# A change to a kernel

A Trainium2 kernel in raw Bass. Each change is traced through the code before it is run; then its result is given, and at the end why.

## The inputs

From the reference program:

~~~python
D_MODEL = 1024
BATCH = 1
SEQ = 512
DEPTH = 2
N_MIXERS = 2
POOL_WINDOWS = (2, 4, 8, 16)
N_POOL_GROUPS = len(POOL_WINDOWS)
POOL_GROUP_DIM = D_MODEL // N_POOL_GROUPS
HEAD_DIM = 64
N_HEADS = D_MODEL // HEAD_DIM
DIL_CONFIGS = ((128, 1), (512, 4), (2048, 16))
N_DIL_GROUPS = len(DIL_CONFIGS)
ATTN_WIDTH = N_HEADS * HEAD_DIM
QKV_WIDTH = N_DIL_GROUPS * 3 * ATTN_WIDTH
D_FF = 2816
MACARON_WEIGHT = 0.5
ALPHA = (2.0 * DEPTH) ** 0.25
BETA = (8.0 * DEPTH) ** -0.25
LN_EPS = 1e-5
MASK_VALUE = -1e30
N_A = DEPTH // 2
N_B = DEPTH - N_A
N_META = 16
A_EXPAND = 128
A_HEADS = D_MODEL // A_EXPAND
A_DV = D_MODEL // A_HEADS
A_CHUNK = 64
B_HEADS = 16
B_HDIM = D_MODEL // B_HEADS
Q_BLOCK = 128
FG_BIAS_INIT = 2.0
D_FF_2 = ((8 * D_MODEL // 3 + 63) // 64) * 64
CONV_W = 3
EPS = 1e-6
_drawn_inputs = setup_inputs
def setup_inputs(seed=0):
    out = dict(first_inputs(seed))
    for name, value in second_inputs(seed + 1).items():
        if name != "x":
            out[name + "_2"] = value
    return out
def setup_inputs(seed=0):
    import zlib
    import numpy as np
    out = dict(_drawn_inputs(seed))
    spreads = {}
    factors = {}
    for name, (base, spread) in spreads.items():
        noise = np.random.default_rng([zlib.crc32(name.encode()), seed]).standard_normal(out[name].shape)
        drawn = base * np.exp(spread * noise) if base else spread * noise
        out[name] = jnp.asarray(drawn.astype(out[name].dtype))
    for name, factor in factors.items():
        out[name] = (out[name] * factor).astype(out[name].dtype)
    return out
~~~

## The kernel

This version passes the check below. Parts that the changes do not touch are left out, as marked.

~~~python
from contextlib import ExitStack
import numpy as np
import concourse.bass as bass
from concourse import mybir
F32 = mybir.dt.float32
F32R = mybir.dt.float32r
ACT = mybir.ActivationFunctionType
ALU = mybir.AluOpType
AX_X = mybir.AxisListType.X
P = 128
D = 1024
KD = D // P
S = 512
# ... lines 14 to 17 left out
KF = FF // P
# ... lines 19 to 30 stand in the diff
HD = 64
DIL = ((64, 1), (64, 4), (64, 16))
R4 = 4
NI = S // R4
# ... lines 35 to 40 left out
NEAR_AT = {1: 0, 3: T - P, 2: 2 * T - 4 * P, 4: 3 * T - 6 * P}
# ... lines 42 to 55 left out
PARAM, N_PARAM = param_columns()
# ... lines 57 to 72 left out
        count = np.minimum(t + w // 2, S) - np.maximum(t - w // 2, 0)
        c[:, C_POOL + g * S:C_POOL + (g + 1) * S] = 1.0 / count
    i = np.arange(P)[:, None]
    steps = np.abs(i - np.arange(NI)[None, :])
# ... lines 77 to 84 left out
        first = query // R4 < (80 if odd else 48)
# ... lines 86 to 99 left out
        u0=0,
# ... lines 101 to 104 left out
        x0=0,
        n0=0,
# ... lines 107 to 113 left out
        a0=0,
        i0=0,
        s0=0,
        y0=0,
    )
    def add(kind, counts={}, **more):
        lead = stages[-1].get("lead", 0) if stages else 0
        held = [st["halved"] for st in stages if "halved" in st][-1:] or [0]
        stages.append(dict(kind=kind, led=max(0, lead - AHEAD), held=held[0], **at, **more))
        for key, n in counts.items():
            at[key + "0"] += n
    def down(kind, units, chunks, lead, **more):
        halved = LATE[len(chunks)]
        sums = dict(q=1 + 2 * (KD + halved), p=KD + halved) if kind == "project" else \
            dict(j=1 + KD + halved, w=KD + halved)
        add(kind, dict(u=units, t=KD, z=halved, e=halved * len(chunks), **sums, **more.pop("counts")),
            chunks=chunks, halved=halved, lead=lead, **more)
    def project(source, src0, chunks, coef, l, j, lead, early=0):
        scaled = (l, j) != (1, 2)
        down("project", len(chunks) * KD, chunks, lead, counts=dict(n=1, x=2 * KD * scaled), source=source,
             src0=src0, coef=coef, l=l, j=j, scaled=scaled, tok=S, early=early)
    def inputs(*outs):
        return dict(i=1, s=2 * KD, y=2 * KD, x=2 * KD) if outs else {}
# ... lines 137 to 146 left out
    ffn1(0, 0, lead=4)
# ... lines 148 to 150 left out
    ffn1(0, 2, lead=4)
    ffn1(1, 0, lead=4)
    add("attend1", dict(u=9 * KD, t=9 * KD))
    project("att", 0, (KD,), 1.0, 1, 1, lead=4, early=RING)
    ffn1(1, 2, lead=2)
    outs = ("norm00",)
# ... lines 157 to 166 left out
STAGES, UNITS = plan()
# ... lines 168 to 215 left out
        both, down = w["ffn_w_up_2"][l], w["ffn_w_down_2"][l]
# ... lines 217 to 234 left out
def build(nc, wstream, xT, metaT, params, consts, out):
    with ExitStack() as ctx:
# ... lines 237 to 244 left out
        def sem(name):
            return ctx.enter_context(nc.semaphore(name))
# ... lines 247 to 250 left out
        res = at("res", [P, KD, T])
        x_hi = at("x_hi", [P, KD, T], F32R)
        x_lo_at = top[0]
        x_lo = at("x_lo", [P, KD, T], F32R)
        par = at("par", [P, N_PARAM])
        ident = at("ident", [P, P])
        mean_w = at("mean_w", [P, P])
# ... lines 258 to 260 left out
        scaled = at("scaled", [P, 2 * 3 * 2 * KD])
        mixer0 = top[0]
        sums = at("sums", [P, 2, T])
        rstd = at("rstd", [P, T])
        pair = at("pair", [P, 2, T])
# ... lines 266 to 284 left out
        bias = at("bias", [P, 4, S])
# ... lines 286 to 290 left out
        mix = at("mix", [P, KD, T], offset=x_lo_at)
# ... lines 292 to 337 left out
        ps = ctx.enter_context(nc.psum_tensor("ps", [P, 8, 512], F32))
# ... lines 339 to 353 left out
        s_stat = sem("s_stat")
        s_var = sem("s_var")
# ... lines 356 to 363 stand in the diff
        s_eps = sem("s_eps")
# ... lines 365 to 371 left out
        s_root1 = sem("s_root1")
# ... lines 373 to 378 stand in the diff
        s_zero = sem("s_zero")
# ... lines 380 to 391 left out
        def psv(slot, tok=S):
# ... lines 393 to 395 left out
        def sbv(ap, tok=S):
# ... lines 397 to 403 left out
        def half_cols(tok, h):
            c0, n = half_of(tok, h)
            return slice(c0, c0 + n)
        def half_bank(slot, tok, h):
            return ps[:, 2 * slot + h, 0:half_of(tok, h)[1]]
        def beside(st, k, tile=None, split=None):
            two = (3, 6) if st["kind"] == "project2" else (2, 5)
            tiles, units = ({-1: (0, 1), two[0]: (2,), two[1]: (3,)},) * 2 \
# ... lines 412 to 420 left out
        def own_units(st):
            n = len(st["chunks"])
            return range(st["u0"] + n * (KD - st["halved"]) + ahead_of(st),
                         st["u0"] + n * KD + (st["lead"] > 0 and n * st["halved"] < RING))
        def early_bank(st, n):
            return n if st["tok"] == S else 2 * n
# ... lines 427 to 438 stand in the diff
            return scaled[:, PARAM[name] + k:PARAM[name] + k + 1]
# ... lines 440 to 443 left out
        def past(eng, s, n):
            if not (isinstance(n, int) and n < 1):
                eng.wait_ge(s, n)
# ... lines 447 to 510 left out
        def _(pe):
# ... lines 512 to 519 left out
            def unit(u, slot, tile_slot, tok, src, k0, kn, first=True, last=True, ready=None, between=None):
                pe.wait_ge(s_lo, u + 1)
                for k in range(kn):
# ... lines 523 to 529 left out
                    if between is not None:
                        between(k)
            late, between = [], []
            def first_units(st, count, tok):
# ... lines 534 to 540 stand in the diff
                    c0, n = half_of(tok, h)
# ... lines 542 to 548 stand in the diff
                        pe.wait_ge(s_xhi, x0 + k + 1)
                    product(0, j, k, w_hi, hi, k == 0, False)
                    product(0, j, k, w_lo, hi, False, False)
# ... lines 552 to 566 stand in the diff
                    product(1, j, k, w_lo, hi, False, False)
# ... lines 568 to 594 left out
            def project(st):
                chunks, tok, halved = st["chunks"], st["tok"], st["halved"]
# ... lines 597 to 602 stand in the diff
                    pe.wait_ge(s_evac, st["t0"] + min(n - RING + 1 + (st["early"] > 0 and tok == S), full))
# ... lines 604 to 609 left out
                for h in range(2):
                    c0, width = half_of(tok, h)
                    for n in range(full, KD):
# ... lines 613 to 615 left out
                        for c, kn in enumerate(chunks):
# ... lines 617 to 619 left out
                            for k in range(kn):
# ... lines 621 to 624 left out
# ... lines 625 to 638 stand in the diff
                if st.get("outs"):
                    between.append(lambda: squares_of(st, 1, range(KD)))
            def sums_of(st, h):
                full = KD - st["halved"]
                if st["kind"] == "project":
                    if not st["n0"]:
# ... lines 645 to 652 stand in the diff
# ... lines 653 to 656 left out
                    pe.wait_ge(s_sum2, st["j0"] + 1 + full + st["halved"] * (h + 1))
# ... lines 658 to 660 left out
            def squares_of(st, h, tiles):
                for k in tiles:
                    pe.wait_ge(s_sqr, st["s0"] + KD * h + k + 1)
                    pe.matmul(ps[:, 2 + h, 0:st["tok"] // 2], mean_w[:, :], square_buffer(st, h, k),
# ... lines 665 to 671 stand in the diff
# ... lines 672 to 849 left out
                def mean_square(n, slot=2):
                    pe.wait_ge(G["sq"], n + 1)
                    for a, c0, w in halves(T):
                        m = pe.matmul(ps[:, 2 * slot + a, 0:w], mean_w[:, :], pair[:, 0, c0:c0 + w],
                                      start=True, stop=True)
                    m.then_inc(G["ms"], 1)
# ... lines 856 to 1005 left out
        def _(act):
            def split(u, slot):
                if isinstance(u, int) and u >= UNITS:
                    return
                act.wait_ge(s_load[slot], (u // RING + 1) * 16 if isinstance(u, int) else (u - slot) * 4 + 16)
                if not (isinstance(u, int) and u < RING):
                    act.wait_ge(s_unit, u - RING + 1)
                act.activation(w_hi[:, slot], raw[:, slot], ACT.Copy).then_inc(s_hi, 1)
# ... lines 1014 to 1032 left out
            def glu(st):
                def body(i):
                    for f in range(2):
# ... lines 1036 to 1042 left out
                        act.activation(pair[:, f, META:T], psv(slot), ACT.Silu).then_inc(s_silu, 1)
# ... lines 1044 to 1046 left out
                        act.activation(h_hi[:, bass.ds(k, 1), META:T].rearrange("p a t -> p (a t)"),
                                       pair[:, f, META:T], ACT.Copy).then_inc(s_hhi, 1)
# ... lines 1049 to 1086 stand in the diff
                if not st["n0"]:
# ... lines 1088 to 1096 left out
                    split(u, u % RING)
# ... lines 1098 to 1108 stand in the diff
            def pool_in(st):
# ... lines 1110 to 1152 left out
                def high(p):
                    act.wait_ge(A["att"], p + 1)
                    act.activation(att_hi[:, p, META:T], att[:, p, META:T], ACT.Copy).then_inc(A["hi"], 1)
# ... lines 1156 to 1187 left out
                def high(k, h):
                    act.wait_ge(s_h, h + 1)
                    act.activation(h_hi[:, bass.ds(k, 1), out].rearrange("p a t -> p (a t)"), pair[:, 1, out],
                                   ACT.Copy).then_inc(s_hhi, 1)
# ... lines 1192 to 1214 left out
            def project2(st):
# ... lines 1216 to 1227 left out
                def late_tile(q):
                    act.wait_ge(s_unit, st["u0"] + len(chunks) * (full + q + 1))
                    take(full + q, 1, full + m + q)
# ... lines 1231 to 1238 left out
                for q in range(m):
                    act.wait_ge(s_ua, st["e0"] + len(chunks) * (q + 1))
                    take(full + q, 0, full + q)
                roots(tok, (0, s_rst, 2 * st["v0"] + 1, 0, s_root1, 4 * st["v0"]))
                other = (1, s_rst, 2 * st["v0"] + 2, 1, s_root1, 4 * st["v0"] + 2)
                if not st["outs"]:
                    beside(st, -1, late_tile, split)
                    for k in range(KD):
                        beside(st, k, late_tile, split)
# ... lines 1248 to 1266 stand in the diff
                    act.activation(rstd[:, half_cols(tok, h)], ps[:, bank, 0:tok // 2], ACT.Ln, bias=eps[:, 0:1])\
                        .then_inc(s_step, 1)
                for h, _, _, _, s_step, done in which:
                    r = rstd[:, half_cols(tok, h)]
# ... lines 1271 to 1304 stand in the diff
                        lambda p: (past(act, G["qin"], n), act.activation(sbv(g_q, T), p, ACT.Copy)),
                        lambda p: (past(act, G["c"], n), act.activation(sbv(g_b, T), p, ACT.Sigmoid)),
# ... lines 1307 to 1333 left out
                def squares(n):
                    act.wait_ge(G["oe"], 2 * n + 2)
                    past(act, G["ms"], n)
                    act.activation(pair[:, 0, :], g_o[:, :], ACT.Square).then_inc(G["sq"], 1)
                def root(n):
                    act.wait_ge(G["eps"], n + 1)
                    act.activation(g_rs[:, :], g_rs[:, :], ACT.Ln).then_inc(G["lnr"], 1)
                    act.wait_ge(G["lnr"], n + 1)
                    act.activation(g_rs[:, :], g_rs[:, :], ACT.Exp, scale=-0.5).then_inc(G["rs"], 1)
                def high(n):
                    act.wait_ge(G["og"], 2 * n + 2)
                    act.activation(h_hi[:, bass.ds(n, 1), :].rearrange("p a t -> p (a t)"), g_o[:, :], ACT.Copy)\
                        .then_inc(s_hhi, 1)
# ... lines 1347 to 1452 left out
                def high(k):
                    act.wait_ge(FX["o"], 2 * (k + 1))
                    act.activation(h_hi[:, k, :], f_o[:, k, :], ACT.Copy).then_inc(s_hhi, 1)
# ... lines 1456 to 1468 left out
        def _(dve):
# ... lines 1470 to 1495 left out
            def glu(st):
                def body(i):
                    for f in range(2):
# ... lines 1499 to 1508 left out
                        dve.tensor_tensor(h_lo[:, h, META:T].rearrange("p a t -> p (a t)"), pair[:, f, META:T],
                                          h_hi[:, h, META:T].rearrange("p a t -> p (a t)").bitcast(F32),
                                          ALU.subtract).then_inc(s_hlo, 1)
# ... lines 1512 to 1517 stand in the diff
                cleared = st["q0"] + 1
# ... lines 1519 to 1524 stand in the diff
                    if k < st["early"]:
# ... lines 1526 to 1529 left out
                    dve.wait_ge(taken, count)
                    dve.wait_ge(s_sum, cleared + 2 * before)
                    dve.tensor_tensor(sums[:, 0, c], sums[:, 0, c], z, ALU.add).then_inc(s_sum, 1)
                    dve.wait_ge(s_sq, st["p0"] + before + 1)
                    dve.tensor_tensor(sums[:, 1, c], sums[:, 1, c], pair[:, 0, c], ALU.add).then_inc(s_sum, 1)
                def late_tile(q):
                    dve.wait_ge(s_unit, st["u0"] + len(chunks) * (full + q + 1))
                    take(full + q, 1, full + m + q, s_evac, st["t0"] + full + q + 1)
                def variance(h):
                    v, r = 10 * st["n0"] + 5 * h, rstd[:, half_cols(S, h)]
                    dve.wait_ge(s_var, v + 1)
                    dve.wait_ge(s_stat, 4 * st["n0"] + 2 * h + 2)
                    dve.tensor_tensor(r, ps[:, 2 + h, 0:S // 2], pair[:, 1, half_cols(S, h)], ALU.subtract)\
# ... lines 1543 to 1578 stand in the diff
                    dve.wait_ge(s_unit, st["u0"] + len(chunks) * (k + 1))
                    take(k, None, k, s_evac, st["t0"] + k + 1)
                for u in own_units(st):
                    split(u, u % RING)
# ... lines 1583 to 1599 stand in the diff
                    w, done = POOL_WINDOWS[g], win_steps(n)
                    h = w // 2
                    dve.wait_ge(s_evac, st["t0"] + n + 1)
                    src, width, step = upad[:, n % 2, PAD - h:PAD - h + S + w - 1], S + w - 1, 1
                    while step < w:
                        width = S + w - 2 * step
                        dst = win[:, done % 2, 0:width]
                        if done:
                            dve.wait_ge(s_win, done)
                        dve.tensor_tensor(dst, src[:, 0:width], src[:, step:step + width], ALU.add).then_inc(s_win, 1)
                        src, step, done = dst, 2 * step, done + 1
# ... lines 1611 to 1617 left out
                def low(n):
                    dve.wait_ge(s_hhi, st["h0"] + n + 1)
                    dve.tensor_tensor(h_lo[:, n, META:T], pair[:, n % 2, META:T], h_hi[:, n, META:T].bitcast(F32),
                                      ALU.subtract).then_inc(s_hlo, 1)
# ... lines 1622 to 1685 left out
                def low(p):
                    dve.wait_ge(A["hi"], p + 1)
                    dve.tensor_tensor(att_lo[:, p, META:T], att[:, p, META:T], att_hi[:, p, META:T].bitcast(F32),
                                      ALU.subtract).then_inc(A["lo"], 1)
# ... lines 1690 to 1752 left out
                def low(k):
                    dve.wait_ge(s_hhi, st["h0"] + k + 1)
                    h = bass.ds(k, 1)
                    dve.tensor_tensor(h_lo[:, h, out].rearrange("p a t -> p (a t)"), pair[:, 1, out],
                                      h_hi[:, h, out].rearrange("p a t -> p (a t)").bitcast(F32),
                                      ALU.subtract).then_inc(s_hlo, 1)
# ... lines 1759 to 1781 left out
            def project2(st):
# ... lines 1783 to 1790 left out
                def late_tile(q):
                    add_square(1, full + m + q)
                def normalise(h, k):
                    c = half_cols(tok, h)
                    if k == 0:
                        dve.wait_ge(s_root1, 4 * st["v0"] + 2 * h + 2)
                    dve.scalar_tensor_tensor(out=mix[:, k, c], in0=mix[:, k, c], scalar=par_of(st["after"], k),
                                             in1=rstd[:, c], op0=ALU.mult, op1=ALU.mult).then_inc(s_mx, 1)
# ... lines 1799 to 1806 left out
                if not st["outs"]:
                    beside(st, -1, late_tile)
                    for k in range(KD):
                        normalise(0, k)
                        beside(st, k - 1, split=split)
                        beside(st, k, late_tile)
                    for k in range(KD):
# ... lines 1814 to 1859 stand in the diff
# ... lines 1860 to 1862 left out
                    for q in range(2):
                        dve.tensor_tensor(g_lb[:, q, :], l[q], g_lb[:, 2, :], ALU.subtract).then_inc(G["lb"], 1)
# ... lines 1865 to 1936 left out
                def low(n):
                    dve.wait_ge(s_hhi, st["h0"] + n + 1)
                    h = bass.ds(n, 1)
                    dve.tensor_tensor(h_lo[:, h, :].rearrange("p a t -> p (a t)"), g_o[:, :],
                                      h_hi[:, h, :].rearrange("p a t -> p (a t)").bitcast(F32),
                                      ALU.subtract).then_inc(s_hlo, 1)
# ... lines 1943 to 2105 left out
                def low(k):
                    dve.wait_ge(s_hhi, st["h0"] + k + 1)
                    dve.tensor_tensor(h_lo[:, k, :], f_o[:, k, :], h_hi[:, k, :].bitcast(F32), ALU.subtract)\
                        .then_inc(s_hlo, 1)
# ... lines 2110 to 2122 left out
            run = dict(load=load, glu=glu, project=project, pool_in=pool_in,
                       pool_group=pool_group, attend1=attend1, glu2=glu2, project2=project2,
                       renorm=renorm, hgrn=hgrn, fox_values=fox_values, fox=fox)
# ... lines 2126 to 2129 left out
        def _(pool):
            def load(st):
                for k in range(KD):
                    pool.wait_ge(s_xlo, KD + k + 1)
# ... lines 2134 to 2156 stand in the diff
                    pool.memset(upad[:, :, :], 0.0).then_inc(s_pad, 1)
                    pool.dma_start(invc[:, :, :], consts[:, C_POOL:C_POOL + 4 * S].rearrange("p (g s) -> p g s", g=4))\
                        .then_inc(s_tab, 16)
                if st["kind"] == "hgrn":
                    pool.wait_ge(s_xlo, st["x0"])
                    pool.dma_start(g_chunk[:, :], consts[:, C_CHUNK:C_CHUNK + T]).then_inc(G["tab"], 16)
                    pool.dma_start(g_keep[:, 0, :], consts[:, C_KEEP:C_KEEP + S]).then_inc(G["tab"], 16)
                if st["kind"] == "fox_values":
                    pool.wait_ge(s_xlo, st["x0"])
                    pool.dma_start(f_mask[:, :], consts[:, C_CAUSAL:C_CAUSAL + P]).then_inc(FX["tab"], 16)
                if st["kind"] == "glu2" and not st["c0"]:
# ... lines 2168 to 2173 stand in the diff
    out = np.zeros((P, N_PARAM), np.float32)
# ... lines 2175 to 2214 left out
~~~

## The check

Each version is built for the chip and then run in the instruction-level simulator with its race detector on. The run must end, and the outputs must be finite and agree with the reference within bounds. A version can fail by a data race, a semaphore race, a deadlock, NaN or inf, wrong values, a read of memory that it has not written, or a refusal by the build. The simulator fills memory that was never written with NaN and refuses most reads of bytes that still belong to an earlier tile.

## Change 1, to the kernel above

~~~diff
--- before.py
+++ after.py
@@ -19,12 +19,12 @@
 FF2 = 2752
 RING = 4
 AHEAD = 2
+SQUARES = 4
 ALPHA = 4.0 ** 0.25
 LN_EPS = 1e-5
 EPS = 1e-6
 POOL_WINDOWS = (2, 4, 8, 16)
 PAD = 8
-ON_SCALAR = (3, 7)
 LATE = {1: 4, 3: 1}
 K_CHUNKS = (8, 8, 6)
 HEADS = 16
@@ -356,8 +356,7 @@
         s_cen = sem("s_cen")
         s_nrm = sem("s_nrm")
         s_aff = sem("s_aff")
-        s_affs = sem("s_affs")
-        s_affv = sem("s_affv")
+        s_scale = sem("s_scale")
         s_xhi = sem("s_xhi")
         s_xlo = sem("s_xlo")
         s_res = sem("s_res")
@@ -373,6 +372,7 @@
         s_root2 = sem("s_root2")
         s_mx = sem("s_mx")
         s_add = sem("s_add")
+        s_addv = sem("s_addv")
         s_sqr = sem("s_sqr")
         s_sqp = sem("s_sqp")
         s_y = sem("s_y")
@@ -427,12 +427,14 @@
         def square_buffer(st, h, k):
             c = half_cols(st["tok"], h)
             if st["kind"] == "renorm":
-                return pair[:, k % 2, c]
+                return (pair[:, 0, c], pair[:, 1, c], sums[:, 0, c], sums[:, 1, c])[k % SQUARES]
             return (pair[:, 1, :], sums[:, 0, :])[k // 2 % 2][:, half_cols(st["tok"], k % 2)]
-        def square_buffers(st):
-            return 2 if st["kind"] == "renorm" else 4
+        def added_on_vector(st):
+            return range(KD - 2, KD) if st["halved"] == 1 else range(0)
         def follower(st):
             return STAGES[STAGES.index(st) + 1]
+        def mean_bank(h):
+            return 1 if h else 6
         def par_of(name, k):
             return par[:, PARAM[name] + k:PARAM[name] + k + 1]
         def scaled_of(name, k):
@@ -534,7 +536,9 @@
                 if st["t0"]:
                     pe.wait_ge(s_evac, st["t0"] - st["held"])
                     pe.wait_ge(s_za, st["z0"])
-                groups = ((0, 1), (2, 3)) if count == 4 else ((0,), (1,))
+                first, groups = (((0, 1, 2), (3,)), ((0, 1), (2, 3))) if count == 4 else (((0, 1),), ((0,), (1,)))
+                both = 3 if count == 4 else 6
+                ahead = (KD // 2 if count == 4 else 0) if between else KD
                 hi, lo = x_src
                 x0 = st["x0"] - 2 * KD
                 def product(h, j, k, w, x, start, stop):
@@ -542,7 +546,7 @@
                     bank, at0 = (2 * j + h, 0) if two_banks(tok) else (2 * j, h * n)
                     return pe.matmul(ps[:, bank, at0:at0 + n], w[:, (st["u0"] + j) % RING, k, :],
                                      x[:, k, c0:c0 + n], start=start, stop=stop)
-                for group, k, j in ((g, k, j) for g in groups for k in range(KD) for j in g):
+                for group, k, j in ((g, k, j) for g in first for k in range(KD) for j in g):
                     if k == 0:
                         pe.wait_ge(s_lo, st["u0"] + j + 1)
                     if j == 0:
@@ -552,15 +556,18 @@
                     for f in late:
                         f(j, k)
                 for k in range(KD):
+                    if k == ahead:
+                        for f in between:
+                            f()
+                        between.clear()
                     pe.wait_ge(s_xlo, x0 + k + 1)
                     for j in range(count):
                         product(0, j, k, w_hi, lo, False, k == KD - 1)
-                for f in between:
-                    f()
-                between.clear()
                 if st["t0"]:
                     pe.wait_ge(s_evac, st["t0"])
-                for group, k, j in ((g, k, j) for g in groups for k in range(KD) for j in g):
+                second = [(k, j) for k in range(both) for j in range(count)] + \
+                    [(k, j) for g in groups for k in range(both, KD) for j in g]
+                for k, j in second:
                     if j == 0:
                         pe.wait_ge(s_xlo, x0 + KD + k + 1)
                     product(1, j, k, w_hi, hi, k == 0, False)
@@ -597,6 +604,7 @@
                 src, s_in, in0 = out_source(st)
                 full = KD - halved
                 steps = squared = 0
+                square_steps = (17, 19, 21) if halved == 1 else range(18, 18 + KD)
                 for n in range(st["early"]):
                     begin(st, n, range(KD - 1, KD))
                 for n in range(st["early"], full):
@@ -625,14 +633,14 @@
                                 steps += h
                                 if h and steps == 5:
                                     sums_of(st, 0)
-                                if h and st.get("outs") and halved > 1 and steps > KD * halved - KD:
+                                if h and st.get("outs") and steps in square_steps:
                                     squares_of(st, 0, [squared])
                                     squared += 1
                             k0 += kn
                 if st.get("outs"):
                     squares_of(st, 0, range(squared, KD))
-                if st["kind"] == "project" and st["scaled"]:
-                    at1 = (0, 5) if halved == 1 else (0, 7)
+                if st.get("scaled") or st.get("outs") and halved > 1:
+                    at1 = (3, 0) if st["kind"] == "project2" else (3, 3) if halved == 1 else (3, 7)
                     late.append(lambda j, k: sums_of(st, 1) if (j, k) == at1 else None)
                 else:
                     sums_of(st, 1)
@@ -645,8 +653,8 @@
                         pe.wait_ge(s_init, 5 * 16)
                     for q in range(2):
                         pe.wait_ge(s_sum, st["q0"] + 2 * full + 2 * st["halved"] * (h + 1) + q)
-                        pe.matmul(ps[:, h + 2 * q, 0:S // 2], mean_w[:, :], sums[:, q, half_cols(S, h)],
-                                  start=True, stop=True).then_inc(s_stat, 1)
+                        pe.matmul(ps[:, 2 + h if q else mean_bank(h), 0:S // 2], mean_w[:, :],
+                                  sums[:, q, half_cols(S, h)], start=True, stop=True).then_inc(s_stat, 1)
                 else:
                     if st["halved"] == 1:
                         pe.wait_ge(s_evac, st["t0"] + 6)
@@ -665,7 +673,7 @@
                               start=k == 0, stop=k == KD - 1).then_inc(s_sqp, 1)
             def renorm(st):
                 squares_of(st, 0, range(KD))
-                late.append(lambda j, k: squares_of(st, 1, [k]) if j == 1 else None)
+                between.append(lambda: squares_of(st, 1, range(KD)))
             def pool_in(st):
                 first_units(st, RING, S)
                 for n in range(RING, KD):
@@ -1049,38 +1057,32 @@
                 body(0)
                 with act.Fori(1, KF // 2) as i:
                     body(i)
+            open_half = []
             def project(st):
                 chunks, full, m = st["chunks"], KD - st["halved"], st["halved"]
                 def square(k, h, before):
                     act.wait_ge(s_sum, st["q0"] + 1 + 2 * before)
                     c = slice(META, T) if h is None else half_cols(S, h)
                     act.activation(pair[:, 0, c], res[:, k, c], ACT.Square).then_inc(s_sq, 1)
+                def mean_square(h):
+                    act.wait_ge(s_stat, 4 * st["n0"] + 2 * h + 1)
+                    act.activation(pair[:, 1, half_cols(S, h)], ps[:, mean_bank(h), 0:S // 2], ACT.Square)\
+                        .then_inc(s_var, 1)
                 def root(h):
-                    v = 10 * st["n0"] + 5 * h
-                    act.wait_ge(s_stat, 4 * st["n0"] + 2 * h + 1)
-                    act.activation(sums[:, 0, half_cols(S, h)], ps[:, h, 0:S // 2], ACT.Copy)
-                    act.activation(pair[:, 1, half_cols(S, h)], ps[:, h, 0:S // 2], ACT.Square).then_inc(s_var, 1)
+                    v, r = 10 * st["n0"] + 5 * h, rstd[:, half_cols(S, h)]
                     act.wait_ge(s_var, v + 3)
-                    r = rstd[:, half_cols(S, h)]
                     act.activation(r, r, ACT.Ln).then_inc(s_var, 1)
                     act.wait_ge(s_var, v + 4)
                     act.activation(r, r, ACT.Exp, scale=-0.5).then_inc(s_var, 1)
                 def affine(h, k):
                     n = 2 * KD * st["n0"] + KD * h + k + 1
                     r = res[:, k, half_cols(S, h)]
-                    gain, bias = f"ln_gain{st['l']}{st['j']}", f"ln_bias{st['l']}{st['j']}"
+                    bias = par_of(f"ln_bias{st['l']}{st['j']}", k)
                     act.wait_ge(s_nrm, n)
                     if not st["scaled"]:
-                        act.activation(r, r, ACT.Identity, bias=par_of(bias, k), scale=par_of(gain, k))\
-                            .then_inc(s_aff, 1)
-                        return
-                    act.activation(x_hi[:, k, half_cols(S, h)], r, ACT.Identity, bias=par_of(bias, k),
-                                   scale=par_of(gain, k)).then_inc(s_xhi, 1)
-                    if k not in ON_SCALAR:
-                        return
-                    act.wait_ge(s_xhi, st["x0"] + KD * h + k + 1)
-                    act.activation(r, r, ACT.Identity, bias=scaled_of(bias, k), scale=scaled_of(gain, k))\
-                        .then_inc(s_affs, 1)
+                        act.activation(r, r, ACT.Identity, bias=bias).then_inc(s_aff, 1)
+                    else:
+                        act.activation(x_hi[:, k, half_cols(S, h)], r, ACT.Identity, bias=bias).then_inc(s_xhi, 1)
                 def late_tile(q):
                     act.wait_ge(s_evac, st["t0"] + full + q + 1)
                     square(full + q, 1, full + m + q)
@@ -1098,11 +1100,51 @@
                 for q in range(m):
                     act.wait_ge(s_za, st["z0"] + q + 1)
                     square(full + q, 0, full + q)
+                nxt = st["u0"] + len(chunks) * KD
+                def lead(j):
+                    if j < st["lead"]:
+                        split(nxt + j, (nxt + j) % RING)
+                mean_square(0)
                 root(0)
-                beside(st, -1, late_tile, split)
-                for k in range(KD):
-                    affine(0, k)
-                    beside(st, k, late_tile, split)
+                if not st["scaled"]:
+                    nxt_st = follower(st)
+                    for k in range(4):
+                        affine(0, k)
+                        renormed(nxt_st, 0, k)
+                    late_tile(0)
+                    lead(1)
+                    for k in range(4, KD):
+                        affine(0, k)
+                        renormed(nxt_st, 0, k)
+                    mean_square(1)
+                    def second_half(k):
+                        affine(1, k)
+                        renormed(nxt_st, 1, k)
+                    open_half.extend((lambda: root(1), second_half))
+                    return
+                if m == 1:
+                    lead(1)
+                    for k in range(3):
+                        affine(0, k)
+                    lead(2)
+                    for k in range(3, KD):
+                        affine(0, k)
+                    lead(3)
+                    late_tile(0)
+                else:
+                    lead(0)
+                    affine(0, 0)
+                    lead(1)
+                    for k in range(1, 4):
+                        affine(0, k)
+                    late_tile(0)
+                    lead(2)
+                    for k in range(4, KD):
+                        affine(0, k)
+                    lead(3)
+                    for q in range(1, m):
+                        late_tile(q)
+                mean_square(1)
                 root(1)
                 for k in range(KD):
                     affine(1, k)
@@ -1248,19 +1290,46 @@
                     roots(tok, other)
                     return
                 nxt = st["u0"] + len(chunks) * KD
+                def lead(j):
+                    if j < st["lead"]:
+                        split(nxt + j, (nxt + j) % RING)
+                def squares(ks):
+                    for k in ks:
+                        square(st, 0, k)
                 if m == 1:
-                    square(st, 0, 0)
-                    split(nxt + 1, (nxt + 1) % RING)
-                    for k in range(1, KD):
-                        square(st, 0, k)
+                    squares((0,))
+                    lead(1)
+                    squares((1, 2, 3))
                     late_tile(0)
+                    squares(range(4, KD))
                 else:
-                    for q, squares in enumerate(((0, 1), (2, 3, 4), (5, 6, 7), ())):
-                        late_tile(q)
-                        split(nxt + q, (nxt + q) % RING)
-                        for k in squares:
-                            square(st, 0, k)
-                next_input(st, other)
+                    late_tile(0)
+                    lead(0)
+                    squares((0, 1, 2))
+                    late_tile(1)
+                    lead(1)
+                    squares((3, 4))
+                    late_tile(2)
+                    squares((5, 6, 7))
+                    lead(2)
+                roots(tok, (0, s_sqp, st["s0"] + KD, 2, s_root2, 4 * st["i0"]))
+                if m == 1:
+                    roots(tok, other)
+                    for k in range(KD):
+                        high(st, 0, k)
+                else:
+                    for k in range(4):
+                        high(st, 0, k)
+                    lead(3)
+                    for k in range(4, KD):
+                        high(st, 0, k)
+                    late_tile(3)
+                    roots(tok, other)
+                for k in range(KD):
+                    square(st, 1, k)
+                roots(tok, (1, s_sqp, st["s0"] + 2 * KD, 3, s_root2, 4 * st["i0"] + 2))
+                for k in range(KD):
+                    high(st, 1, k)
             def roots(tok, *which):
                 for h, s_ms, ready, bank, s_step, done in which:
                     act.wait_ge(s_ms, ready)
@@ -1271,34 +1340,33 @@
                     act.wait_ge(s_step, done + 1)
                     act.activation(r, r, ACT.Exp, scale=-0.5).then_inc(s_step, 1)
             def square(st, h, k):
-                n = KD * h + k
-                if st["kind"] == "renorm":
-                    act.wait_ge(s_aff, n + 1)
+                if h == 0 and k in added_on_vector(st):
+                    act.wait_ge(s_addv, k - added_on_vector(st)[0] + 1)
                 else:
-                    act.wait_ge(s_add, st["a0"] + n + 1)
-                lag = square_buffers(st)
-                past(act, s_sqp, st["s0"] + n + 1 - lag if k >= lag else st["s0"] + KD * h)
+                    act.wait_ge(s_add, st["a0"] + KD * h + k + 1)
+                squared(st, h, k)
+            def renormed(st, h, k):
+                act.wait_ge(s_aff, KD * h + k + 1)
+                squared(st, h, k)
+            def squared(st, h, k):
+                past(act, s_sqp, st["s0"] + KD * h + (k + 1 - SQUARES if k >= SQUARES else 0))
                 act.activation(square_buffer(st, h, k), res[:, k, half_cols(st["tok"], h)], ACT.Square)\
                     .then_inc(s_sqr, 1)
-            def next_input(st, *other):
-                def high(h, k):
-                    act.wait_ge(s_y, st["y0"] + KD * h + k + 1)
-                    c = half_cols(st["tok"], h)
-                    act.activation(x_hi[:, k, c], mix[:, k, c], ACT.Copy).then_inc(s_xhi, 1)
+            def high(st, h, k):
+                act.wait_ge(s_y, st["y0"] + KD * h + k + 1)
+                c = half_cols(st["tok"], h)
+                act.activation(x_hi[:, k, c], mix[:, k, c], ACT.Copy).then_inc(s_xhi, 1)
+            def renorm(st):
+                root_of_layer, second_half = open_half
                 roots(st["tok"], (0, s_sqp, st["s0"] + KD, 2, s_root2, 4 * st["i0"]))
+                root_of_layer()
                 for k in range(KD):
-                    high(0, k)
-                    if k == 1:
-                        roots(st["tok"], *other)
+                    high(st, 0, k)
                 for k in range(KD):
-                    square(st, 1, k)
+                    second_half(k)
                 roots(st["tok"], (1, s_sqp, st["s0"] + 2 * KD, 3, s_root2, 4 * st["i0"] + 2))
                 for k in range(KD):
-                    high(1, k)
-            def renorm(st):
-                for k in range(KD):
-                    square(st, 0, k)
-                next_input(st)
+                    high(st, 1, k)
             def hgrn(st):
                 def products(n, odd):
                     out = (
@@ -1512,6 +1580,7 @@
                 body(0)
                 with dve.Fori(1, KF // 2) as i:
                     body(i)
+            open_half = []
             def project(st):
                 chunks, full, m = st["chunks"], KD - st["halved"], st["halved"]
                 tok = st["tok"]
@@ -1519,6 +1588,8 @@
                 dve.memset(sums[:, :, :], 0.0).then_inc(s_sum, 1)
                 if not st["n0"]:
                     dve.wait_ge(s_res, KD + 1)
+                else:
+                    dve.wait_ge(s_scale, 2 * KD * st["n0"])
                 def take(k, h, before, taken, count):
                     c = slice(META, T) if h is None else half_cols(S, h)
                     src = psv(k % RING) if h is None else half_bank(k % RING, S, h)
@@ -1543,36 +1614,24 @@
                         .then_inc(s_var, 1)
                     dve.wait_ge(s_var, v + 2)
                     dve.tensor_scalar(r, r, 0.0, LN_EPS, ALU.max, ALU.add).then_inc(s_var, 1)
+                gain, bias = (f"ln_{name}{st['l']}{st['j']}" for name in ("gain", "bias"))
+                def centre(h, k):
+                    c = half_cols(S, h)
+                    dve.tensor_tensor(res[:, k, c], res[:, k, c], ps[:, mean_bank(h), 0:S // 2], ALU.subtract)\
+                        .then_inc(s_cen, 1)
                 def normalise(h, k):
                     n, c = 2 * KD * st["n0"] + KD * h + k + 1, half_cols(S, h)
                     if k == 0:
                         dve.wait_ge(s_var, 10 * st["n0"] + 5 * h + 5)
                     dve.wait_ge(s_cen, n)
-                    dve.tensor_tensor(res[:, k, c], res[:, k, c], rstd[:, c], ALU.mult).then_inc(s_nrm, 1)
-                def affine(h, k):
-                    if not 0 <= k < KD or not st["scaled"] or k in ON_SCALAR:
-                        return
-                    c, gain, bias = half_cols(S, h), f"ln_gain{st['l']}{st['j']}", f"ln_bias{st['l']}{st['j']}"
+                    dve.scalar_tensor_tensor(out=res[:, k, c], in0=res[:, k, c], scalar=par_of(gain, k),
+                                             in1=rstd[:, c], op0=ALU.mult, op1=ALU.mult).then_inc(s_nrm, 1)
+                def low(h, k):
+                    c = half_cols(S, h)
                     dve.wait_ge(s_xhi, st["x0"] + KD * h + k + 1)
-                    dve.tensor_scalar(res[:, k, c], res[:, k, c], scaled_of(gain, k), scaled_of(bias, k),
-                                      ALU.mult, ALU.add).then_inc(s_affv, 1)
-                def low(h, k):
-                    if k < 0 or not st["scaled"]:
-                        return
-                    c = half_cols(S, h)
-                    if k in ON_SCALAR:
-                        dve.wait_ge(s_affs, len(ON_SCALAR) * (2 * st["n0"] + h) + ON_SCALAR.index(k) + 1)
-                    else:
-                        dve.wait_ge(s_affv, (KD - len(ON_SCALAR)) * (2 * st["n0"] + h) +
-                                    sum(i not in ON_SCALAR for i in range(k + 1)))
-                    dve.scalar_tensor_tensor(out=x_lo[:, k, c], in0=res[:, k, c], scalar=1.0 / ALPHA,
-                                             in1=x_hi[:, k, c].bitcast(F32), op0=ALU.mult, op1=ALU.subtract)\
+                    dve.scalar_tensor_tensor(out=x_lo[:, k, c], in0=res[:, k, c], scalar=par_of(bias, k),
+                                             in1=x_hi[:, k, c].bitcast(F32), op0=ALU.add, op1=ALU.subtract)\
                         .then_inc(s_xlo, 1)
-                def step(h, k):
-                    if k < KD:
-                        normalise(h, k)
-                    affine(h, k - 1)
-                    low(h, k - 2)
                 for k in range(full):
                     for c in range(len(chunks)):
                         split_ahead(st, k, len(chunks), c, ahead_of(st))
@@ -1583,17 +1642,63 @@
                 for q in range(m):
                     dve.wait_ge(s_ua, st["e0"] + len(chunks) * (q + 1))
                     take(full + q, 0, full + q, s_za, st["z0"] + q + 1)
+                nxt = st["u0"] + len(chunks) * KD
+                def lead(j):
+                    if j < st["lead"]:
+                        split(nxt + j, (nxt + j) % RING)
+                def pairs(h, ks):
+                    for k in ks:
+                        centre(h, k)
+                        normalise(h, k)
                 variance(0)
-                beside(st, -1, late_tile)
-                for k in range(KD):
-                    step(0, k)
-                    beside(st, k - 1, split=split)
-                    beside(st, k, late_tile)
-                step(0, KD)
-                step(0, KD + 1)
+                for k in range(4):
+                    centre(0, k)
+                for k in range(4):
+                    normalise(0, k)
+                if not st["scaled"]:
+                    pairs(0, (4, 5))
+                    late_tile(0)
+                    pairs(0, (6, 7))
+                    lead(1)
+                    variance(1)
+                    centre(1, 0)
+                    centre(1, 1)
+                    def second_half():
+                        for k in range(KD):
+                            normalise(1, k)
+                            if k + 2 < KD:
+                                centre(1, k + 2)
+                    open_half.append(second_half)
+                    return
+                if m == 1:
+                    lead(1)
+                    lead(2)
+                    pairs(0, range(4, KD))
+                    lead(3)
+                    late_tile(0)
+                else:
+                    lead(0)
+                    lead(1)
+                    late_tile(0)
+                    lead(2)
+                    pairs(0, range(4, KD))
+                    lead(3)
+                    for q in range(1, m):
+                        late_tile(q)
+                for k in range(KD // 2):
+                    low(0, k)
                 variance(1)
-                for k in range(KD + 2):
-                    step(1, k)
+                for k in range(KD // 2, KD):
+                    low(0, k)
+                centre(1, 0)
+                centre(1, 1)
+                for k in range(KD + 1):
+                    if k < KD:
+                        normalise(1, k)
+                    if k + 2 < KD:
+                        centre(1, k + 2)
+                    if k:
+                        low(1, k - 1)
             def pool_in(st):
                 def mixed(n):
                     g = n // 2
@@ -1814,46 +1919,63 @@
                         normalise(1, k)
                     return
                 nxt = st["u0"] + len(chunks) * KD
-                if m == 1:
-                    normalise(0, 0)
-                    split(nxt + 1, (nxt + 1) % RING)
-                    for k in range(1, KD):
-                        normalise(0, k)
-                    late_tile(0)
-                else:
-                    for q, tiles in enumerate(((0, 1, 2), (3, 4, 5), (6, 7), ())):
-                        for k in tiles:
-                            normalise(0, k)
-                        late_tile(q)
-                        split(nxt + q, (nxt + q) % RING)
-                def add(k):
-                    c = half_cols(tok, 1)
-                    dve.wait_ge(s_mx, st["a0"] + KD + k + 1)
-                    dve.tensor_tensor(res[:, k, c], res[:, k, c], mix[:, k, c], ALU.add).then_inc(s_add, 1)
+                def lead(j):
+                    if j < st["lead"]:
+                        split(nxt + j, (nxt + j) % RING)
+                def add(h, k, done):
+                    c = half_cols(tok, h)
+                    dve.wait_ge(s_mx, st["a0"] + KD * h + k + 1)
+                    dve.tensor_tensor(res[:, k, c], res[:, k, c], mix[:, k, c], ALU.add).then_inc(done, 1)
                 def second_half():
                     for k in range(KD + 1):
                         if k < KD:
                             normalise(1, k)
                         if k:
-                            add(k - 1)
-                next_input(st, second_half)
-            def next_input(st, other=None):
-                name = st["outs"][0]
-                for h in range(2):
-                    c = half_cols(st["tok"], h)
-                    dve.wait_ge(s_root2, 4 * st["i0"] + 2 * h + 2)
-                    for k in range(KD + 1):
-                        if k < KD:
-                            dve.scalar_tensor_tensor(out=mix[:, k, c], in0=res[:, k, c], scalar=par_of(name, k),
-                                                     in1=rstd[:, c], op0=ALU.mult, op1=ALU.mult).then_inc(s_y, 1)
-                        if k:
-                            dve.wait_ge(s_xhi, st["x0"] + KD * h + k)
-                            dve.tensor_tensor(x_lo[:, k - 1, c], mix[:, k - 1, c], x_hi[:, k - 1, c].bitcast(F32),
-                                              ALU.subtract).then_inc(s_xlo, 1)
-                    if h == 0 and other:
-                        other()
+                            add(1, k - 1, s_add)
+                for k in range(KD):
+                    normalise(0, k)
+                if m == 1:
+                    for k in added_on_vector(st):
+                        add(0, k, s_addv)
+                    late_tile(0)
+                    lead(1)
+                else:
+                    for q in range(3):
+                        late_tile(q)
+                        lead(q)
+                inputs(st, 0)
+                if m == 1:
+                    second_half()
+                    lows(st, 0, range(KD))
+                else:
+                    lead(3)
+                    lows(st, 0, (0, 1))
+                    late_tile(3)
+                    lows(st, 0, (2, 3))
+                    second_half()
+                    lows(st, 0, range(4, KD))
+                inputs(st, 1, True)
+            def inputs(st, h, with_lows=False):
+                name, c = st["outs"][0], half_cols(st["tok"], h)
+                dve.wait_ge(s_root2, 4 * st["i0"] + 2 * h + 2)
+                for k in range(KD):
+                    dve.scalar_tensor_tensor(out=mix[:, k, c], in0=res[:, k, c], scalar=par_of(name, k),
+                                             in1=rstd[:, c], op0=ALU.mult, op1=ALU.mult).then_inc(s_y, 1)
+                    if with_lows and k:
+                        lows(st, h, (k - 1,))
+                if with_lows:
+                    lows(st, h, (KD - 1,))
+            def lows(st, h, ks):
+                c = half_cols(st["tok"], h)
+                for k in ks:
+                    dve.wait_ge(s_xhi, st["x0"] + KD * h + k + 1)
+                    dve.tensor_tensor(x_lo[:, k, c], mix[:, k, c], x_hi[:, k, c].bitcast(F32),
+                                      ALU.subtract).then_inc(s_xlo, 1)
             def renorm(st):
-                next_input(st)
+                inputs(st, 0)
+                open_half[0]()
+                lows(st, 0, range(KD))
+                inputs(st, 1, True)
             def hgrn(st):
                 one_less = 3
                 def bounds():
@@ -2134,23 +2256,27 @@
                     pool.tensor_scalar(res[:, k, META:T], res[:, k, META:T], ALPHA, None, ALU.mult).then_inc(s_res, 1)
                 pool.wait_ge(s_init, 5 * 16)
                 pool.tensor_scalar(scaled[:, :], par[:, 0:2 * 3 * 2 * KD], ALPHA, None, ALU.mult).then_inc(s_res, 1)
-            def centre(st):
+            def scale_residual(st):
+                bias = f"ln_bias{st['l']}{st['j']}"
+                pool.wait_ge(s_xlo, st["x0"] + 2 * KD)
                 for h in range(2):
                     c = half_cols(S, h)
-                    pool.wait_ge(s_var, 10 * st["n0"] + 5 * h + 1)
                     for k in range(KD):
-                        pool.tensor_tensor(res[:, k, c], res[:, k, c], sums[:, 0, c], ALU.subtract).then_inc(s_cen, 1)
+                        pool.tensor_scalar(res[:, k, c], res[:, k, c], ALPHA, scaled_of(bias, k), ALU.mult, ALU.add)\
+                            .then_inc(s_scale, 1)
             def add_mixed(st):
                 for h in range(1 if st["outs"] else 2):
                     c = half_cols(st["tok"], h)
-                    for k in range(KD):
+                    mine = [k for k in range(KD) if not st["outs"] or k not in added_on_vector(st)]
+                    for k in mine:
                         pool.wait_ge(s_mx, st["a0"] + KD * h + k + 1)
-                        pool.tensor_tensor(res[:, k, c], res[:, k, c], mix[:, k, c], ALU.add).then_inc(s_add, 1)
-            for st in STAGES:
+                        pool.tensor_tensor(res[:, k, c], res[:, k, c], mix[:, k, c], ALU.add)\
+                            .then_inc(s_add, 1 + (KD - len(mine) if k == mine[-1] else 0))
+            for n, st in enumerate(STAGES):
                 if st["kind"] == "load":
                     load(st)
                 if st["kind"] == "project":
-                    centre(st)
+                    pool.wait_ge(s_stat, 4 * st["n0"] + 4)
                 if st["kind"] == "project2":
                     add_mixed(st)
                 if st["kind"] == "pool_in":
@@ -2168,6 +2294,8 @@
                     pool.memset(upad2[:, :, 0:2], 0.0).then_inc(s_zero, 1)
                 if st["kind"] == "attend1":
                     pool.dma_start(bias[:, :, :], consts[:, C_BIAS:C_BIAS + N_BIAS].rearrange("p (a n) -> p a n", a=4)).then_inc(s_tab, 16)
+                if n and STAGES[n - 1]["kind"] == "project" and STAGES[n - 1]["scaled"]:
+                    scale_residual(STAGES[n - 1])
 def win_steps(n):
     return sum(POOL_WINDOWS[k // 2].bit_length() - 1 + 2 for k in range(n))
 def table(w):
~~~

### Trace

**Step 1. The hunks in order.**
- Constants: `SQUARES = 4` is new; `ON_SCALAR` goes.
- Semaphores: `s_affs` and `s_affv` go; `s_scale` and `s_addv` come.
- Helpers: renorm gets four square buffers (pair, sums); new `added_on_vector`; `mean_bank(h)` is bank 6 or 1.
- `first_units`: group j=3 goes last; `between` runs at k == `ahead`; the second-half order changes.
- PE `project`: new `square_steps`, and new late positions for `sums_of(st, 1)`.
- `sums_of`: the mean goes to `mean_bank(h)`, the mean square to bank 2+h.
- PE `renorm`: second-half squares move to `between`.
- ACT `project`: the mean is read from PSUM, the gain moves away, splits and late tiles are reordered, `open_half` is added.
- ACT `project2`: a new order of squares, late tiles and leads, then roots and highs. ACT `renorm` is split.
- DVE `project`: `centre` moves here from Pool, gain joins `normalise`, `low` adds the bias.
- DVE `project2`/`renorm`: `inputs`, `lows`, `add`.
- Pool: `scale_residual` replaces `centre`; `add_mixed` skips tiles 6 and 7 for one late tile with `outs`, its last increment being larger.

**Step 2. Mean banks.** Can bank 6 be overwritten while `centre(0, k)` reads it? At `steps == 5`, `sums_of(st, 0)` waits `s_sum` for all half-0 takes, so tile 7's half in bank 6 is evacuated. Where the project is scaled, the next writer is `product(0, 3, k)`. Group `(3,)` comes after `(0, 1, 2)`, whose loop covers all eight k, and the first-half inputs follow `s_nrm`, which follows `s_cen`. DVE also issues `lead(3)` after `pairs(0, range(4, KD))`, and `normalise` waits `s_cen`. Closed.

Bank 1 is read by `centre(1, k)` up to k=7, while `low(1, 0)` is issued after `centre(1, 3)`. That releases `product(1, 0, 0)`, which writes bank `2*j` at column `h*n` when `two_banks(tok)` is false. The body of `two_banks` is left out; `early_bank` treats tok == S as one bank per tile, which suggests banks 0, 2, 4 and 6 and no clash. Not decided by a printed line.

**Step 3. ACT and DVE on one PSUM bank.** `mean_square(0)` reads bank 6 and increments `s_var`. `variance(0)` waits `s_var` at v+1 before anything else, and `centre` follows it. The two engines do not meet in that bank, which the Trainium skill's PSUM page would call a collision even for two reads. Each DVE instruction here has at most one PSUM input.

**Step 4. Layer-norm arithmetic.** `normalise` gives r = centred·gain·rstd. `x_hi` is Identity of r with the bias, and `x_lo` is (r + bias) − x_hi. Pool then writes ALPHA·r + ALPHA·bias after waiting for all 16 `s_xlo`. The next project waits `s_scale` at `2 * KD * n0`, for example 16 for n0=1, which one pass of `scale_residual` (2·8) supplies. The values agree.

**Step 5. `s_add` and `s_addv`.** With one late tile and `outs`, `mine` is 0..5 and the last increment is 1 + 2 = 3, so half 0 still adds 8. Half-1 adds on DVE come after `inputs(st, 0)`, which waits `s_root2`, so half-1 increments cannot pre-empt half-0 waits. The Trainium skill says compute semaphores step by 1; no printed line shows the builder refusing a 3. `s_addv` is waited for from zero, which suits a single such stage; the plan lines are left out.

**Step 6. Renorm.** Half-0 squares use pair and sums columns whose project readers finished before `s_nrm`. For k=4, `squared` waits `s_sqp` at s0+1. PE reaches `squares_of(st, 0, ...)` after `sums_of(st, 1)`, which needs DVE's `late_tile(0)`. ACT issues its own `late_tile(0)` after only four affines, so the chain moves.

**Step 7. Project2 with four late tiles: PE.** `LATE = {1: 4, 3: 1}`, so halved = 4 means one chunk, and `(KD,)` gives kn = 8. full = 4. The counter `steps += h` sits inside `for k in range(kn)`, so the second half runs steps 1..32: tile 4 in 1–8, tile 5 in 9–16, tile 6 in 17–24, tile 7 in 25–32. The old condition `steps > KD * halved - KD` gave 25..32, which confirms the unit of the counter.

The new `square_steps = range(18, 18 + KD)` is 18..25. `squares_of(st, 0, [squared])` therefore runs with k=0 at step 18, k=3 at 21, k=4 at 22, k=5 at 23, k=6 at 24 and k=7 at 25. Each first waits `s_sqr` at s0+k+1.

**Step 8. The same stage: ACT.** The order is `late_tile(0)`, `lead(0)`, squares 0–2, `late_tile(1)`, `lead(1)`, squares 3–4, `late_tile(2)`, squares 5–7, `lead(2)`. `late_tile(q)` begins with `act.wait_ge(s_unit, st["u0"] + len(chunks) * (full + q + 1))`. For q=2 that is u0+7, so unit 6 (tile 6) must have finished its second half.

Does tile 6 finish before PE asks for square 5? Tile 6's last product is step 24. PE at step 23 waits `s_sqr` ≥ s0+6. ACT has supplied five (0..4), and its sixth is queued behind `late_tile(2)`, which waits for step 24. PE cannot reach step 24 until square 5 exists.

Could square 5 come from elsewhere? `.then_inc(s_sqr, 1)` stands only in ACT's `squared`, and ACT is strict FIFO. Could `s_unit` reach u0+7 earlier? The line that increments it is left out, but `split` relies on it to free a weight slot, and the slot of unit 6 is needed through step 24; `late_tile` likewise uses it as the sign that the second-half bank is full. The increment cannot properly precede step 24.

**Step 9. Did the old order avoid it?** Square 5 was asked for at step 30, after tile 6 ended at 24, and ACT issued 5–7 after `late_tile(2)`. That moved. With one late tile, steps 17, 19 and 21 ask for squares 0, 1 and 2; ACT issues `squares((0,))`, then `lead(1)`, which needs that tile's first unit (step 8), then squares 1–3, ahead of `late_tile(0)`. That branch moves on.

**Step 10. Weighing.** The circular wait of steps 7 and 8 does not depend on timing: PE holds at step 23 for square 5, and ACT holds before square 5 for PE's step 24. The one unseen line is the placement of the `s_unit` increment, and its uses leave little room. The bank 1 question of step 2 and the increment of 3 are weaker. The forecast is a hang in the first four-late-tile `project2` that has outputs.

Verdict before the run: it deadlocks (chance of passing: 8 in 100).

### Result

The version deadlocked.

~~~text
DeadlockException: Deadlock detected!
simulate(): machine quiescent with 45 timeline(s) still parked — deadlock:
  core 0 I-10291: parked on SemWait { wait: SyncWait { sync_type: semaphore, id: 160, ant_name: Some("s_sqr"), wait_mode: sem_ge_imm, wait_value: Some(22), wait_reg: None }, receive_overhead_ns: 29 }
  core 0 I-17687: parked on SemWait { wait: SyncWait { sync_type: semaphore, id: 116, ant_name: Some("s_unit"), wait_mode: sem_ge_imm, wait_value: Some(409), wait_reg: None }
~~~

## Trying a fix

Steps 7 and 8 found it: `s_sqr` 22 is s0 = 16 plus square 5's count 6, asked for at step 23; `s_unit` 409 is u0 + 7, likely with u0 = 402, in `late_tile(2)`. Squares 5 to 7 must be requested after step 24.

~~~diff
--- before.py
+++ after.py
@@ -605,5 +605,5 @@
                 full = KD - halved
                 steps = squared = 0
-                square_steps = (17, 19, 21) if halved == 1 else range(18, 18 + KD)
+                square_steps = (17, 19, 21) if halved == 1 else (*range(18, 23), *range(25, 28))
                 for n in range(st["early"]):
                     begin(st, n, range(KD - 1, KD))
~~~

Squares 0 to 4 need tile 5 finished at step 16 and keep steps 18 to 22. Squares 5 to 7 move to 25 to 27, after tile 6 ends at 24, so `late_tile(2)` can pass. All eight requests remain, and half 0's roots need no step beyond 27. The moved waits add no new write. A second fault hidden by the hang, such as step 2's bank question, is the main risk. Chance of passing: 84 in 100.

The patched version passed the check.

The pass confirms the new request steps; the patched version was not run on a chip. It cures the circular wait and gives up requesting squares 5 to 7 at steps 23 to 25. "must be requested after step 24" holds only while ACT's order stays, which is another place to mend. "Squares 0 to 4 need tile 5" is true of 3 and 4; squares 0 to 2 follow `late_tile(0)`, on tile 4.

## Why change 1 failed

The deciding rule is that a wait must not stand ahead, on its in-order engine, of work that the awaited engine needs first. It comes from the code, with the Trainium skill's strict FIFO for ScalarE and program-order matmuls. Before the change, `steps > KD * halved - KD` kept all eight requests past tile 6. A chip would hang too, since no schedule can satisfy these semaphore waits; not run there.

The trace in hindsight. The forecast of a hang was right. Steps 7 and 8 decided it, and they hold.

Step 8 rested on the left-out line that increments `s_unit`; the parked waits bear its reading out.

Step 2 left bank 1 open because the body of `two_banks` is left out, and step 5 left the increment of 3 open. The patched version keeps both; its pass settles them for the check and says nothing about a chip.

To carry over. When a change makes one engine ask earlier for another's results inside a product loop, number the loop steps and check that every result asked for at a step is issued, on its in-order queue, before any wait that a later step satisfies.
